# A change to a kernel

A Trainium2 kernel in raw Bass. Each change is traced through the code before it is run; then its result is given, and at the end why.

## The inputs

From the reference program:

~~~python
D_MODEL = 1024
BATCH = 1
SEQ = 256
DEPTH = 2
CTX_LEN = 256
GRID_W = 64
D_MIX = D_MODEL
DIFF_HEADS = 4
DIFF_HEAD_DIM = 32
DIFF_V_DIM = 2 * DIFF_HEAD_DIM
DIFF_WIDTH = DIFF_HEADS * DIFF_V_DIM
HGRN_HEADS = 4
HGRN_K = 128
HGRN_V = 128
HGRN_WIDTH = HGRN_HEADS * HGRN_V
HGRN_CHUNK = 32
SWA_Q_HEADS = 4
SWA_KV_HEADS = 2
SWA_GROUP = SWA_Q_HEADS // SWA_KV_HEADS
SWA_HEAD_DIM = 64
SWA_WIDTH = SWA_Q_HEADS * SWA_HEAD_DIM
WINDOW = 128
Q_BLOCK = 128
D_FF = 2816
N_EXPERTS = 8
TOP_K = 2
ROPE_BASE = 10000.0
NORM_EPS = 1e-6
IN_SIZES = (DIFF_WIDTH,) * 3 + (HGRN_WIDTH,) * 5 + (SWA_WIDTH, SWA_KV_HEADS * SWA_HEAD_DIM, SWA_KV_HEADS * SWA_HEAD_DIM)
D_IN = sum(IN_SIZES)
N_DENSE = (DEPTH + 1) // 2
N_MOE = DEPTH // 2
F32 = jnp.float32
kernel_name = 'hymba_style_diffusion_hybrid_trunk'
_drawn_inputs = setup_inputs
def setup_inputs(seed: int = 0) -> dict:
    key = jax.random.key(seed)
    ks = jax.random.split(key, 24)
    nrm = lambda k, shape, s: jax.random.normal(k, shape, F32) * s
    gain = lambda k, shape: 1.0 + 0.02 * jax.random.normal(k, shape, F32)
    return {
        'x': nrm(ks[0], (BATCH, SEQ, D_MODEL), 1.0),
        'c': nrm(ks[1], (BATCH, D_MODEL), 1.0),
        'ctx': nrm(ks[2], (BATCH, CTX_LEN, D_MODEL), 1.0),
        'c_ctx': nrm(ks[3], (D_MODEL,), 1.0),
        'ada_w': nrm(ks[4], (DEPTH, D_MODEL, 6 * D_MODEL), 0.5 * D_MODEL ** -0.5),
        'ada_b': nrm(ks[5], (DEPTH, 6 * D_MODEL), 0.02),
        'norm_mix_g': gain(ks[6], (DEPTH, D_MODEL)),
        'norm_ffn_g': gain(ks[7], (DEPTH, D_MODEL)),
        'w_in': nrm(ks[8], (DEPTH, D_MODEL, D_IN), D_MODEL ** -0.5),
        'w_out': nrm(ks[9], (DEPTH, D_MIX, D_MODEL), D_MIX ** -0.5),
        'diff_qk_norm_g': gain(ks[10], (DEPTH, 2, DIFF_HEAD_DIM)),
        'diff_lambda': nrm(ks[11], (DEPTH, 4, DIFF_HEAD_DIM), 0.1),
        'diff_subln_g': gain(ks[12], (DEPTH, DIFF_V_DIM)),
        'hgrn_lb_logits': nrm(ks[13], (2, DEPTH, HGRN_WIDTH), 0.5),
        'hgrn_norm_g': gain(ks[14], (DEPTH, HGRN_V)),
        'swa_qk_norm_g': gain(ks[15], (DEPTH, 2, SWA_HEAD_DIM)),
        'swa_sink': nrm(ks[16], (DEPTH, SWA_Q_HEADS), 0.5),
        'ffn_w1': nrm(ks[17], (N_DENSE, D_MODEL, D_FF), D_MODEL ** -0.5),
        'ffn_w3': nrm(ks[18], (N_DENSE, D_MODEL, D_FF), D_MODEL ** -0.5),
        'ffn_w2': nrm(ks[19], (N_DENSE, D_FF, D_MODEL), D_FF ** -0.5),
        'moe_router': nrm(ks[20], (N_MOE, D_MODEL, N_EXPERTS), D_MODEL ** -0.5),
        'moe_w1': nrm(ks[21], (N_MOE, N_EXPERTS, D_MODEL, D_FF), D_MODEL ** -0.5),
        'moe_w3': nrm(ks[22], (N_MOE, N_EXPERTS, D_MODEL, D_FF), D_MODEL ** -0.5),
        'moe_w2': nrm(ks[23], (N_MOE, N_EXPERTS, D_FF, D_MODEL), D_FF ** -0.5),
    }
def setup_inputs(seed=0):
    import zlib
    import numpy as np
    out = dict(_drawn_inputs(seed))
    spreads = {}
    factors = {'norm_mix_g': 6.389,
     'norm_ffn_g': 3.872,
     'diff_qk_norm_g': 8.0,
     'diff_lambda': 2.712,
     'diff_subln_g': 50.52,
     'hgrn_lb_logits': 8.0,
     'hgrn_norm_g': 6.904,
     'swa_qk_norm_g': 8.0,
     'swa_sink': 8.0}
    for name, (base, spread) in spreads.items():
        noise = np.random.default_rng([zlib.crc32(name.encode()), seed]).standard_normal(out[name].shape)
        drawn = base * np.exp(spread * noise) if base else spread * noise
        out[name] = jnp.asarray(drawn.astype(out[name].dtype))
    for name, factor in factors.items():
        out[name] = (out[name] * factor).astype(out[name].dtype)
    return out
~~~

## The kernel

This version passes the check below. Parts that the changes do not touch are left out, as marked.

~~~python
from contextlib import ExitStack
import math
import numpy as np
import concourse.bass as bass
import concourse.mybir as mybir
F32 = mybir.dt.float32
U8 = mybir.dt.uint8
BF16 = mybir.dt.bfloat16
I32 = mybir.dt.int32
ALU = mybir.AluOpType
ACT = mybir.ActivationFunctionType
AX = mybir.AxisListType
P = 128
D = 1024
KC = D // P
NT = 4
CTX_TILES, LAT_TILES = (0, 1), (2, 3)
DEPTH = 2
D_IN = 3840
D_FF = 2816
FC = D_FF // P
N_EXP = 8
EPS = 1e-6
GRID_W = 64
WINDOW = 128
NH = 4
C_AQK, C_AV, C_BQ, C_BI, C_BFF, C_BFB, C_BG, C_C = 0, 512, 768, 1280, 1792, 2304, 2816, 3328
LEVELS = [1, 2, 4, 8, 16, 32, 64]
FT = [(0, 512), (512, 512), (1024, 512), (1536, 512), (2048, 512), (2560, 256)]
K_ID, K_TRI, K_ONE, K_IOTA, K_C32, K_S32, K_C64, K_S64, K_SWA, K_REV, K_SELT, K_E12, K_SEL8 = range(13)
K_WIDTH = {K_ID: 128, K_TRI: 128, K_ONE: 128, K_IOTA: 128, K_C32: 64, K_S32: 64, K_C64: 128,
           K_S64: 128, K_SWA: 256, K_REV: 16, K_SELT: 256, K_E12: 24, K_SEL8: 8}
K_AT = {k: sum(K_WIDTH[j] for j in range(k)) for k in K_WIDTH}
K_ALL = sum(K_WIDTH.values())
def constants():
    k = np.zeros((P, K_ALL), np.float32)
    def put(name, a):
        a = np.asarray(a, np.float32)
        k[:a.shape[0], K_AT[name]:K_AT[name] + a.shape[1]] = a
# ... lines 40 to 62 left out
    put(K_REV, np.broadcast_to(np.tile(8.0 - np.arange(8), 2), (P, 16)))
# ... lines 64 to 77 left out
def bc(ap, axis, n):
    ap = ap.unsqueeze(axis)
    shape = list(ap.shape)
    shape[axis] = n
    return ap.to_broadcast(shape)
def trunk(nc, t):
    ctx = ExitStack()
    with ctx:
        def sb(name, shape, dt=F32):
            return ctx.enter_context(nc.sbuf_tensor(name, shape, dt))
        sems = {}
        def S(name):
            if name not in sems:
                sems[name] = ctx.enter_context(nc.semaphore(name))
            return sems[name]
        X = sb("X", [P, NT, D])
        GATE = sb("GATE", [P, 2, 2, D])
        K = sb("K", [P, K_ALL])
        BYTES = sb("BYTES", [P, 1792], U8)
        M8 = BYTES[:, 0:len(LEVELS) * P].rearrange("p (n t) -> p n t", t=P)
        ARENA = sb("ARENA", [P, 161 * 256])
        MT = sb("MT", [P, DEPTH, 6, KC, 2])
        SC = sb("SC", [P, KC, 32])
        VECS = sb("VECS", [P, 48])
        GMIX = VECS[:, 0:16].rearrange("p (l k) -> p l k", l=DEPTH)
        GFFN = VECS[:, 16:32].rearrange("p (l k) -> p l k", l=DEPTH)
        LBL = VECS[:, 32:48].rearrange("p (d l h) -> p d l h", d=2, l=DEPTH)
        QKG = sb("QKG", [P, DEPTH, 2, 32])
        SUBG = sb("SUBG", [P, DEPTH, 64])
        HNG = sb("HNG", [P, DEPTH, 128])
        SQKG = sb("SQKG", [P, DEPTH, 2, 64])
        SINK = sb("SINK", [P, DEPTH, NH])
        NSINK = sb("NSINK", [P, DEPTH, NH])
        LBT = sb("LBT", [P, 6, 2, NH])
        LAM = sb("LAM", [P, DEPTH, 6])
        ROUT = sb("ROUT", [P, KC, N_EXP])
        NEGH = sb("NEGH", [P, 64])
        STAT = sb("STAT", [P, 3, 96])
        PS = ctx.enter_context(nc.psum_tensor("PS", [P, 8, 512], F32))
        def B(i):
            return PS[:, i, :]
        def kc(name, w=None):
            return K[:, K_AT[name]:K_AT[name] + (w or K_WIDTH[name])]
        ident = kc(K_ID)
        def A(at, *shape):
            n = int(np.prod(shape))
            a = int(at * 256)
            v = ARENA[:, a:a + n]
            names = "abcde"[:len(shape)]
            if len(shape) == 1:
                return v
            return v.rearrange(f"p ({' '.join(names)}) -> p {' '.join(names)}", **dict(zip(names[1:], shape[1:])))
        ST = A(100, NH, 512)
        Q = A(16, NH, 512)
        QP = [A(32, NH, 512), A(24, NH, 512)]
        KE = [A(40, NH, 512), A(48, NH, 512)]
        FG = [A(56, NH, 512), A(64, NH, 512)]
        TB = [A(108, 1024), A(112, 1024)]
        KEX = A(116, NH, 512)
        SST = A(56, 3, 2, NH, P)
        KDT = A(68, 2, NH, P)
        V = A(72, NT, 512)
        G = A(80, NT, 512)
        AQK = A(88, NT, 512)
        AV = A(96, NT, 256)
        CQKV = A(100, NT, 512)
        MIXAC = A(88, NT, 512)
        MIXB = A(16, NT, 512)
        XN = A(24, NT, D)
        HT = A(0, KC, 512)
        TMP = A(108, NT, 512)
        TMP2 = A(116, NT, 512)
        QKT = A(108, 4, 512)
        CT = A(116, 3, 512)
        AST = A(122, 6, 32, 2)
        EX = A(24, 4, 2, 512)
        AT = A(124, 2, 512)
        SQ = A(124, NT, 256)
        SQJ = A(40, NT, 512)
        SQX = [A(0, NT, D), A(93, NT, D), A(93, NT, D), A(20, NT, D)]
        LAMV = A(68, DEPTH, 4, 32)
        ROWS = A(57, P)
        MASKF = A(60, len(LEVELS) * P)
        YT = A(24, 2, 512)
        ADAB = [A(124, 512), A(101, 512)]
        MROW = [A(126, 512), A(103, 512)]
        def parts(at, kib, *shape):
            v = ARENA[:, 256 * at:256 * (at + kib)].bitcast(BF16).rearrange(
                "p (h a b) -> p h a b", h=2, b=shape[-1])
            return v[:, 0], v[:, 1]
        ACTH, ACTL = parts(16, 44, FC, 512)
        HTH, HTL = parts(113, 16, KC, 512)
        MTH, MTL = parts(0, 16, KC, 512)
        WSPLIT = [parts(61 + 16 * i, 16, KC, 512) for i in range(2)]
        HSPLIT = [parts(145 + 8 * i, 8, KC // 2, 512) for i in range(2)]
        UT = A(93, 4, 512)
        FTMP = A(61, 8, 512)
        in_layer0 = {
            "proj_mm": 8 * NT, "proj_act": 5 * NT, "proj_dve": 3 * NT,
            "qk_sq": 2, "qk_ss": 2, "qk_ms": 2, "qk_rstd": 2, "qk_x": 1 + NT, "qk_gained": 4, "qk_turned": 12,
            "qk_rotated": 4,
            "s_kt": 6, "s_kd": 6, "s_kv": 6, "s_st": 6 * NH, "s_o": NT, "s_sq": NT * NH, "t_tp": 7,
            "t_act": 4, "t_dve": 3, "dp_x": NT, "o_gated": 2 * NT,
            "o_added": 2 * NT, "out_mm": 2 * NT}
        for p in range(2):
            in_layer0.update({f"h{p}_mm": 1 + len(LEVELS), f"h{p}_taken": 1 + len(LEVELS), f"h{p}_keys": 2 * len(LEVELS)})
            for d in range(2):
                in_layer0.update({f"h{d}{p}_qp": 1, f"h{d}{p}_upd": 3 * len(LEVELS)})
        for step in ("s", "mx", "nb", "exp", "r", "ratio", "p", "pt", "at", "pv", "o"):
            in_layer0["a_" + step] = 2 * NH * NT
        def since(L, name):
            return L * in_layer0[name]
        RAW_AT = {"R0": A(129, KC, 512), "R1": A(145, KC, 512), "E0": A(40, KC, 512), "E1": A(72, KC, 512),
                  "E2": A(24, KC, 512),
                  "H0": A(129, KC // 2, 512), "H1": A(137, KC // 2, 512)}
        BLOCKS = {"R0": (0, 1), "R1": (2, 3), "E0": (4,), "E1": (5,), "E2": (6,), "H0": (0,), "H1": (1,)}
        free = {6: ("norm_tp", KC)}
        loads = {place: 0 for place in RAW_AT}
        slot_users = {"W": [], "H": []}
        items = {}
        def rows_of(v):
            return v.rearrange("p k n -> p (k n)").rearrange("p (c n) -> p c n", n=D)
        def item(key, place, pieces, used, split=False, part=lambda v: v):
            loads[place] += 16 * len(pieces)
            it = dict(place=place, full=loads[place], raw=part(RAW_AT[place]),
                      place_free=sorted({free[b] for b in BLOCKS[place] if b in free}),
                      loads=[(ada_view(RAW_AT[place]) if where == "ada" else
                              RAW_AT[place][:, :, where] if where else rows_of(part(RAW_AT[place])), src)
                             for where, src in pieces])
            items[key] = it
            for b in BLOCKS[place]:
# ... lines 209 to 221 left out
        def cols(w, a, n):
            return w.rearrange("(k p) n -> p k n", p=P)[:, :, a:a + n]
        def proj_units(L):
            out = []
            lat = LAT_TILES if L == DEPTH - 1 else range(NT)
            for key, kind, c0, w, eng in (
                    ("aqk", "N", C_AQK, 512, "dve"), ("c", "N", C_C, 512, "dve"),
                    ("bff", "T", C_BFF, 512, "act"), ("bfb", "T", C_BFB, 512, "act"),
                    ("bq", "T", C_BQ, 512, "act"), ("av", "N", C_AV, 256, "dve"),
                    ("bi", "N", C_BI, 512, "act"), ("bg", "N", C_BG, 512, "act")):
                for u in (lat if key == "bg" else range(4)):
                    out.append((key, u, kind, c0, w, eng))
            return out
        def ada_view(v):
            return v.rearrange("p k n -> p (k n)").rearrange("p (k n) -> p k n", n=2048)
        def ada_item(L, j, place):
            i, kk = divmod(j, 4)
            src = t["ada_w"][L].rearrange("(k p) n -> p k n", p=P)[:, 2 * kk:2 * kk + 2, 2048 * i:2048 * i + 2048]
            item(("ada", L, j), place, [("ada", src)], ("ada_mm", 12 * L + j + 1))
        SPLIT_ITEMS = [(w, n) for n in range(len(FT)) for w in ("w1", "w3")] + [("w2", n) for n in range(6)]
        ADA_CHUNKS = {40 * (j + 1) // 12: j for j in range(12)}
        FFN_LOADS = [(4 * (m - 2) + 1, 0, key) for m, key in enumerate(SPLIT_ITEMS)]
        FFN_LOADS += [(0 if j == 0 else 40 * j // 12, 1, ("ada", 1, j)) for j in range(12)]
        FFN_LOADS = [key for _, _, key in sorted(FFN_LOADS, key=lambda load: load[:2])]
        for L in range(DEPTH):
# ... lines 247 to 286 left out
        def raw_full(eng, key):
            it = items[key]
            eng.wait_ge(S(f"ring_full_{it['place']}"), it["full"])
            return it["raw"]
        def act_split(act, key):
            it, raw = items[key], raw_full(act, key)
            if it["slot_free"]:
                act.wait_ge(S(it["slot_free"][0]), it["slot_free"][1])
            act.activation(it["hi"], raw, ACT.Copy).then_inc(S("split_hi"), 1)
        def dve_split(dve, key):
            it = items[key]
            dve.wait_ge(S("split_hi"), it["number"])
            dve.tensor_tensor(it["lo"], it["raw"], it["hi"], ALU.subtract).then_inc(S("split_lo"), 1)
        def pe_parts(pe, key):
            it = items[key]
            pe.wait_ge(S("split_lo"), it["number"])
            return it["hi"], it["lo"]
        def gate(L, which, r):
            return GATE[:, which, r, :] if L == 0 else GATE[:, 0, 1 - which, :]
        ENG = ("pe", "act", "dve", "pool")
        stage_count = {e: 0 for e in ENG}
        def stage_end(eng, me):
            eng.drain().then_inc(S(f"{me}_stage_done"), 1)
            stage_count[me] += 1
            for other in ENG:
                if other != me:
                    eng.wait_ge(S(f"{other}_stage_done"), stage_count[me])
        def rng(L):
            return (0, 1) if L < DEPTH - 1 else (1,)
        def tiles(L):
            return range(NT) if L < DEPTH - 1 else LAT_TILES
        block = ctx.enter_context(nc.Block())
        ADA_ACC = 7
        def ada_steps(L, i):
            turned = [("turned", 0, 0)]
            if i == 0:
                return turned
            return turned + [("gate", 2 * (i - 1) + half, r) for half in range(2) for r in rng(L)]
        def ada_bank(L, i):
            return 7 if (L, i) in ((0, 1), (0, 2)) else 6
        ada_first, count = {}, 0
        for L in range(DEPTH):
# ... lines 329 to 331 left out
        def ada_end(L, i):
            return ada_first[L, i] + len(ada_steps(L, i))
# ... lines 334 to 353 left out
        def act_ada_row(act, L, i):
            act.wait_ge(S("ada_mm"), 12 * L + 4 * i + 4)
            if 3 * L + i >= 1:
                act.wait_ge(S("ada_spread"), ada_first[L, i])
            act.activation(MROW[L], B(ADA_ACC), ACT.Copy).then_inc(S("ada_row"), 1)
        def pe_ada_spread(pe, L, i, step):
            kind, g, r = ada_steps(L, i)[step]
# ... lines 361 to 373 left out
        def dve_ada_cp(dve, L, i, step):
            kind, g, r = ada_steps(L, i)[step]
            b = ada_bank(L, i)
            dve.wait_ge(S("ada_spread"), ada_first[L, i] + step + 1)
            if kind == "gate":
                half = g % 2
                dve.tensor_copy(gate(L, i - 1, r)[:, 512 * half:512 * half + 512], B(b)).then_inc(S("ada_cp"), 1)
                return
            src = B(b)[:, 0:32].rearrange("p (c m h r) -> p m h c r", c=4, m=2, h=2)
            for m in {0: (0, 1), 1: (3,), 2: (4,)}[i]:
                ins = dve.tensor_copy(MT[:, L, m, :, :].rearrange("p (h c) r -> p h c r", h=2), src[:, m % 2])
            ins.then_inc(S("ada_cp"), 1)
        def dve_ada_gain(dve, L, m):
            g = {1: GMIX, 4: GFFN}[m]
            dve.wait_ge(S("ada_cp"), ada_first[L, 0 if m == 1 else 2] + 1)
            dve.scalar_tensor_tensor(out=MT[:, L, m, :, :], in0=MT[:, L, m, :, :], scalar=1.0, in1=bc(g[:, L, :], 2, 2),
                                     op0=ALU.add, op1=ALU.mult).then_inc(S("ada_gained"), 1)
        def norm_tiles(L, which):
            return list(range(NT)) if which == 0 else list(tiles(L))
        def act_squares(act, v):
            L, which = divmod(v, 2)
            tt = norm_tiles(L, which)
            for j, x in enumerate(tt):
                if v == 0 and x % 2 == 0:
                    act.wait_ge(S("ctx_loaded" if x == 0 else "x_loaded"), 16)
                if v == 2:
                    act.wait_ge(S("ffn_added"), 2 * x + 2)
                if which == 1:
                    act.wait_ge(S("o_added"), since(L, "o_added") + len(tt) + j + 1)
                act.activation(SQX[v][:, x, :], X[:, x, :], ACT.Square,
                               accum_out=STAT[:, 0, x:x + 1]).then_inc(S("norm_ss"), 1)
        def turn_bank(v, k):
            return (0, 1, 2, 3, 5, 0, 1, 2)[k] if v == 0 else k % 4
# ... lines 407 to 423 left out
        def pool_norm(pool, v):
            n, (L, which) = "norm_", divmod(v, 2)
            tt = norm_tiles(L, which)
            a, b = tt[0], tt[-1] + 1
            pool.wait_ge(S(n + "ss"), 4 * v + len(tt))
            if v == 0:
                pool.wait_ge(S("filled"), 2)
            pool.tensor_scalar(STAT[:, 1, a:b], STAT[:, 0, a:b], 1.0 / D, EPS, ALU.mult, ALU.add).then_inc(S(n + "ms"), 1)
            pool.wait_ge(S(n + "ms"), v + 1)
            pool.tensor_tensor(STAT[:, 2, a:b], STAT[:, 1, a:b], NEGH[:, 0:b - a], ALU.pow).then_inc(S(n + "rstd"), 1)
# ... lines 434 to 467 left out
        FIRST = 6 * NT
        FILL_BANKS = (7, 6)
        def proj_places(L):
            seen = {"act": 0, "dve": 0}
            for n, (key, u, kind, c0, w, eng) in enumerate(proj_units(L)):
                i = seen[eng]
                seen[eng] += 1
                bank = FILL_BANKS[(n - FIRST) % 2] if n >= FIRST else i % 4 if eng == "act" else 4 + i % 3
                yield key, u, kind, w, eng, bank, i
        ADA_IN_PROJ = {}
        for j in range(4, 12):
            ADA_IN_PROJ.setdefault((2, 3, 4, 5, 8, 9, 10, 11)[j - 4], []).append(("mm", j))
        for i, at in ((1, (6, 6, 6, 7, 7)), (2, (16, 16, 17, 17, 18))):
            for step in range(5):
                ADA_IN_PROJ.setdefault(at[step], []).append(("spread", i, step))
        def proj_part(L, key, u, w):
            late = L == DEPTH - 1 and (key == "bq" or key in ("aqk", "c") and u in CTX_TILES)
            return slice(256, 512) if late else slice(0, 512 if key in ("bff", "bfb", "bq") else w)
        def pe_proj_mm(pe, L, n, k):
            key, u, kind, w, eng, bank, i = list(proj_places(L))[n]
            slot, part = items[key, L]["raw"], proj_part(L, key, u, w)
            if kind == "T":
                mm = pe.matmul(B(bank)[:, part], slot[:, k, P * u:P * u + P], HT[:, k, part], start=k == 0, stop=k == KC - 1)
            else:
                mm = pe.matmul(B(bank)[:, part], HT[:, k, P * u:P * u + P], slot[:, k, part], start=k == 0, stop=k == KC - 1)
            if k == KC - 1:
                mm.then_inc(S("proj_mm"), 1)
# ... lines 495 to 508 left out
        def gate_units(L):
            return len(proj_units(L)) - FIRST - NT
        def pe_proj_fill(pe, L, step):
            j, k = divmod(step, KC)
            if k == 0:
                key, u, kind, w, eng, bank, i = list(proj_places(L))[FIRST + j]
                if key == "bi" and u == 0 or key == "bg" and u == proj_units(L)[-1][1] - (NT if L == 0 else 2) + 1:
                    raw_full(pe, (key, L))
                if j == 1:
                    pe.wait_ge(S("t_act"), since(L, "t_act") + 4)
                if j >= 2:
                    pe.wait_ge(S("proj_act"), since(L, "proj_act") + i - 1)
            pe_proj_mm(pe, L, FIRST + j, k)
        def act_proj_one(act, L, n):
            key, u, kind, w, eng, bank, i = list(proj_places(L))[n]
            act.wait_ge(S("proj_mm"), since(L, "proj_mm") + n + 1)
            if key == "bq":
                part = proj_part(L, key, u, w)
                act.activation(Q[:, u, part], B(bank)[:, part], ACT.Silu).then_inc(S("proj_act"), 1)
            elif key in ("bi", "bg"):
                act.activation((V if key == "bi" else G)[:, u, :], B(bank),
                               ACT.Copy if key == "bi" else ACT.Silu).then_inc(S("proj_act"), 1)
            else:
                d = 0 if key == "bff" else 1
                act.activation(FG[d][:, u, :], B(bank), ACT.Sigmoid)
                act.activation(KE[d][:, u, :], B(bank), ACT.Sigmoid, scale=-1.0).then_inc(S("proj_act"), 1)
        def act_proj_first(act, L):
            if L == 0:
                act_ada_row(act, 0, 1)
            for n in range(2 * NT, 5 * NT):
                if L == 0 and n == 3 * NT:
                    act_ada_row(act, 0, 2)
                act_proj_one(act, L, n)
        def dve_proj_one(dve, L, n):
            key, u, kind, w, eng, bank, i = list(proj_places(L))[n]
            part = proj_part(L, key, u, w)
            dve.wait_ge(S("proj_mm"), since(L, "proj_mm") + n + 1)
            dve.tensor_copy({"aqk": AQK, "c": CQKV, "av": AV}[key][:, u, part], B(bank)[:, part]).then_inc(S("proj_dve"), 1)
        def dve_proj_first(dve, L):
            for n in range(2 * NT):
# ... lines 549 to 589 left out
        def pool_qk(pool, L):
# ... lines 591 to 598 left out
            for x in LAT_TILES:
                for src, dim, g, kcos, ksin in ((AQK[:, x, :], 32, 16, K_C32, K_S32),
# ... lines 601 to 615 left out
                    pool.wait_ge(S(n + "turned"), since(L, n + "turned") + k)
                    pool.tensor_tensor(src, TMP[:, x, 0:w], TMP2[:, x, 0:w], ALU.add).then_inc(S(n + "rotated"), 1)
                    pool.wait_ge(S(n + "rotated"), since(L, n + "rotated") + k // 3)
        PAIRS = [slice(0, 2), slice(2, 4)]
        def first_query(L):
            return 256 if L == DEPTH - 1 else 0
        def dve_gates(dve, L):
            dve.wait_ge(S("proj_act"), since(L, "proj_act") + 2 * NH)
            for d in range(2):
                for h in range(NH):
                    dve.tensor_scalar(FG[d][:, h, :], FG[d][:, h, :], LBT[:, 5, d, h:h + 1], LBT[:, 4, d, h:h + 1],
                                      ALU.mult, ALU.add)
                    dve.tensor_scalar(KE[d][:, h, :], KE[d][:, h, :], LBT[:, 5, d, h:h + 1], None, ALU.mult)
        def hgrn_queries(eng, L, d, p):
            a = first_query(L)
            eng.tensor_tensor(QP[d][:, PAIRS[p], a:], Q[:, PAIRS[p], a:], FG[d][:, PAIRS[p], a:],
                              ALU.mult).then_inc(S(f"h{d}{p}_qp"), 1)
        def hgrn_double(eng, L, d, p, n_level):
            n, m, a = f"h{d}{p}_", LEVELS[n_level], first_query(L)
            def totals(level):
                flat = FG[d].rearrange("p a b -> p (a b)") if level % 2 == 0 else TB[d]
                w = NH * 512 // LEVELS[level] if level < len(LEVELS) else NH * NT
                return flat[:, w // 2 * p:w // 2 * (p + 1)]
            tv = totals(n_level).rearrange("p (g b h) -> p g b h", g=2, h=2)
            early, late = (0, 1) if d == 0 else (1, 0)
            qv = QP[d][:, PAIRS[p], a:].rearrange("p g (b h m) -> p g b h m", h=2, m=m)[:, :, :, late, :]
            kv = KE[d][:, PAIRS[p], :].rearrange("p g (b h m) -> p g b h m", h=2, m=m)[:, :, :, early, :]
            eng.wait_ge(S(f"h{p}_mm"), since(L, f"h{p}_mm") + n_level + 2)
            eng.wait_ge(S(n + "qp"), since(L, n + "qp") + 1)
            if n_level:
                eng.wait_ge(S(n + "upd"), since(L, n + "upd") + 3 * n_level)
            for g in range(2):
                qt = tv[:, g, a // (2 * m):, early]
                ins = eng.tensor_tensor(qv[:, g], qv[:, g], bc(qt, 2, m), ALU.mult)
            ins.then_inc(S(n + "upd"), 1)
            for g in range(2):
                ins = eng.tensor_tensor(kv[:, g], kv[:, g], bc(tv[:, g, :, late], 2, m), ALU.mult)
            ins.then_inc(S(n + "upd"), 1)
            new = totals(n_level + 1).rearrange("p (g b) -> p g b", g=2)
            eng.tensor_tensor(new, tv[:, :, :, 0], tv[:, :, :, 1], ALU.mult).then_inc(S(n + "upd"), 1)
        SIDE = NH * 512
        def crossed_queries(h, x, m):
            a = 256 * 24 + 512 * h + P * x
            v = ARENA[:, a:a + 2 * (SIDE + m)].rearrange("p (g w) -> p g w", g=2)[:, :, 0:P]
            return v.rearrange("p g (b two m) -> p b g two m", two=2, m=m)[:, :, :, 0, :]
        def act_cross_keys(act, L, n_level, p):
            a, m = first_query(L), LEVELS[n_level]
            if n_level:
                act.wait_ge(S(f"h{p}_mm"), since(L, f"h{p}_mm") + n_level + 1)
            for d in range(2):
                if n_level:
                    act.wait_ge(S(f"h{d}{p}_upd"), since(L, f"h{d}{p}_upd") + 3 * n_level)
                def halves(v):
                    return v[:, PAIRS[p], a:].rearrange("p g (b h m) -> p g b h m", h=2, m=m)[:, :, :, d, :]
                act.activation(halves(KEX), halves(KE[d]), ACT.Copy).then_inc(S(f"h{p}_keys"), 1)
        def level_bank(n_level, p):
            return 2 * ((2 * (n_level + 1) + p) % 3)
        def pe_levels(pe, L):
            ts = list(tiles(L))
            for n_level in range(-1, len(LEVELS)):
                for p in range(2):
                    if n_level >= 0:
                        for d in range(2):
                            n = f"h{d}{p}_"
                            if n_level == 0:
                                pe.wait_ge(S(n + "qp"), since(L, n + "qp") + 1)
                            else:
                                pe.wait_ge(S(n + "upd"), since(L, n + "upd") + 3 * n_level)
                        pe.wait_ge(S(f"h{p}_keys"), since(L, f"h{p}_keys") + 2 * n_level + 2)
                    at = 2 * (n_level + 1) + p
                    if at >= 3:
                        pe.wait_ge(S(f"h{1 - p}_taken"), since(L, f"h{1 - p}_taken") + (at - 3) // 2 + 1)
                    for h in range(2 * p, 2 * p + 2):
                        bank = B(level_bank(n_level, p) + h % 2)
                        for x in ts:
                            c = slice(P * x, P * x + P)
                            if n_level < 0:
                                pe.matmul(bank[:, c], KE[0][:, h, c], Q[:, h, c], start=True, stop=False)
                                mm = pe.matmul(bank[:, c], KE[1][:, h, c], Q[:, h, c], start=False, stop=True)
                                continue
                            mm = pe.matmul(bank[:, c], KEX[:, h, c], crossed_queries(h, x, LEVELS[n_level]), start=True, stop=True)
                    mm.then_inc(S(f"h{p}_mm"), 1)
                    w = KC * gate_units(L)
                    for step in range(w * at // 16, w * (at + 1) // 16):
                        pe_proj_fill(pe, L, KC * NT + step)
        def act_levels(act, L):
            taken = 0
            for n_level in range(len(LEVELS)):
                for p in range(2):
                    act_cross_keys(act, L, n_level, p)
                    done = KC * gate_units(L) * (2 * n_level + p + 1) // 16 // KC
                    while taken < done:
                        act_proj_one(act, L, FIRST + NT + taken)
                        taken += 1
            for j in range(taken, gate_units(L)):
                act_proj_one(act, L, FIRST + NT + j)
        def dve_take(dve, L, p, n_level):
            ts = list(tiles(L))
            a, nt = P * ts[0], len(ts)
            bank = level_bank(n_level, p)
            dve.wait_ge(S(f"h{p}_mm"), since(L, f"h{p}_mm") + n_level + 2)
            src = PS[:, bank:bank + 2, a:].rearrange("p g (x t) -> p g x t", t=P)
            dst = ST[:, PAIRS[p], a:].rearrange("p g (x t) -> p g x t", t=P)
            if n_level < 0:
                ins = dve.tensor_tensor(dst, src, bc(bc(ident, 1, nt), 1, 2), ALU.mult)
            else:
                dve.wait_ge(S(f"h{p}_taken"), since(L, f"h{p}_taken") + n_level + 1)
                ins = dve.copy_predicated(dst, bc(bc(M8[:, n_level, :], 1, nt), 1, 2), src)
            ins.then_inc(S(f"h{p}_taken"), 1)
        DVE_SIDES, POOL_SIDES = (0, 1), ()
        def dve_levels(dve, L):
            for p in range(2):
                for d in DVE_SIDES:
                    hgrn_queries(dve, L, d, p)
            for p in range(2):
                dve_take(dve, L, p, -1)
            for n_level in range(len(LEVELS)):
                for p in range(2):
                    for d in DVE_SIDES:
                        hgrn_double(dve, L, d, p, n_level)
                for p in range(2):
                    dve_take(dve, L, p, n_level)
        def pool_levels(pool, L):
            for p in range(2):
                for d in POOL_SIDES:
                    hgrn_queries(pool, L, d, p)
            for n_level in range(len(LEVELS)):
                for p in range(2):
                    for d in POOL_SIDES:
                        hgrn_double(pool, L, d, p, n_level)
        def pe_mix(pe, L):
            pe_norm(pe, L, 0)
            pe_proj_first(pe, L)
            pe_qkt(pe, L)
            pe_att(pe, L)
        def act_mix(act, L):
            act_norm(act, L, 0)
            act_proj_first(act, L)
            act_qkt(act, L)
            act_att(act, L)
        def dve_mix(dve, L):
            dve_norm(dve, L, 0)
            dve_proj_first(dve, L)
            dve_qkt(dve, L)
            dve_att(dve, L)
        ORDER = [(0, 1, 2, 3), (1, 0, 3, 2)]
        def pe_states(pe, L):
# ... lines 763 to 779 left out
            pe.wait_ge(S(n + "st"), since(L, n + "st") + 6 * NH)
            for j, x in enumerate(tiles(L)):
                c = slice(P * x, P * x + P)
                for h in range(NH):
                    o = B(j)[:, P * h:P * h + P]
                    v = V[:, x, P * h:P * h + P]
                    pairs = [(ST[:, h, c], v)]
                    for d in range(2):
                        i = ORDER[d].index(x)
# ... lines 789 to 793 left out
        def act_states(act, L):
            n = "s_"
            rows, nt = out_rows(L)
            for i in range(3):
                for d in range(2):
# ... lines 799 to 801 left out
                    act.activation(KDT[:, d, :, :], B(4 * (i % 2) + d).rearrange("p (h k) -> p h k", k=P),
                                   ACT.Copy).then_inc(S(n + "kd"), 1)
            for j in range(nt):
                act.wait_ge(S(n + "o"), since(L, n + "o") + j + 1)
# ... lines 806 to 833 left out
        def pool_states(pool, L):
            nt = out_rows(L)[1]
            for n, dim, a, ready in (("dp_", 64, 0, L + 1), ("s_", 128, 48, since(L, "s_sq") + NH * nt)):
                pool.wait_ge(S("dp_ss" if n == "dp_" else "s_sq"), ready)
                b = a + NH * nt
                pool.tensor_scalar(STAT[:, 1, a:b], STAT[:, 0, a:b], 1.0 / dim, EPS, ALU.mult, ALU.add).then_inc(S(n + "ms"), 1)
                pool.wait_ge(S(n + "ms"), L + 1)
                pool.tensor_tensor(STAT[:, 2, a:b], STAT[:, 1, a:b], NEGH[:, 0:b - a], ALU.pow).then_inc(S(n + "rstd"), 1)
        def out_rows(L):
            ts = list(tiles(L))
            return slice(ts[0], ts[-1] + 1), len(ts)
# ... lines 845 to 867 left out
        def units(L):
            return [(kind, h, x) for x in tiles(L) for h in range(NH) for kind in "DW"]
        def keys(x):
            return 256 if x in CTX_TILES else 512
        def pe_qkt(pe, L):
            n = "t_"
            pe.wait_ge(S("qk_rotated"), since(L, "qk_rotated") + 4)
            pe.wait_ge(S("proj_act"), since(L, "proj_act") + 3 * NT)
            pe.wait_ge(S("proj_dve"), since(L, "proj_dve") + 3 * NT)
            if L == 0:
                pe.wait_ge(S("ada_cp"), ada_end(0, 2))
            for b in range(7):
                for x in range(NT):
                    src = AQK[:, x, P * b:P * b + P] if b < 4 else CQKV[:, x, P * (b - 4):P * (b - 3)]
                    mm = pe.transpose(B(b)[:, P * x:P * x + P], src, ident)
                mm.then_inc(S(n + "tp"), 1)
        def act_qkt(act, L):
            for b in range(0, 7, 2):
                act.wait_ge(S("t_tp"), since(L, "t_tp") + b + 1)
                act.activation(QKT[:, b, :] if b < 4 else CT[:, b - 4, :], B(b), ACT.Copy).then_inc(S("t_act"), 1)
        def dve_qkt(dve, L):
            for b in range(1, 7, 2):
                dve.wait_ge(S("t_tp"), since(L, "t_tp") + b + 1)
                dve.tensor_copy(QKT[:, b, :] if b < 4 else CT[:, b - 4, :], B(b)).then_inc(S("t_dve"), 1)
        def fill_range(L, s):
            total, steps = KC * (NT - 1), len(units(L)) + 3
            return range(KC + total * s // steps, KC + total * (s + 1) // steps)
        def pe_att(pe, L):
# ... lines 896 to 900 left out
            for s in range(len(us) + 3):
# ... lines 902 to 923 left out
                if 2 <= s < len(us) + 2:
                    u = s - 2
                    pe.wait_ge(S(n + "p"), since(L, n + "p") + u + 1)
                    if u >= 1:
                        pe.wait_ge(S(n + "at"), since(L, n + "at") + u)
                    for k in range(keys(us[u][2]) // P):
                        mm = pe.transpose(B(4)[:, P * k:P * k + P], EX[:, u % 4, 0, P * k:P * k + P], ident)
                    mm.then_inc(S(n + "pt"), 1)
                if s >= 3:
                    u = s - 3
                    kind, h, x = us[u]
                    pe.wait_ge(S(n + "at"), since(L, n + "at") + u + 1)
                    if u >= 1:
                        pe.wait_ge(S(n + "o"), since(L, n + "o") + u)
# ... lines 938 to 942 left out
        def act_att(act, L):
            n, us = "a_", units(L)
            act_proj_one(act, L, FIRST)
            for s in range(len(us) + 3):
                if s < len(us):
# ... lines 948 to 957 left out
                    else:
                        act.activation(AST[:, 3, s, 0:1], SINK[:, L, h:h + 1], ACT.Exp, bias=AST[:, 1, s, 0:1])
                        ins = act.activation(EX[:, s % 4, 0, 0:nk], B(2 * (s % 2))[:, 0:nk], ACT.Exp, bias=AST[:, 1, s, 0:1],
                                             scale=64 ** -0.5, accum_out=AST[:, 2, s, 0:1])
                    ins.then_inc(S(n + "exp"), 1)
                for step in fill_range(L, s - 1) if s else ():
                    if step % KC == KC - 1:
                        act_proj_one(act, L, FIRST + step // KC)
                if 2 <= s < len(us) + 2:
# ... lines 967 to 969 left out
                    if u >= 2:
                        act.wait_ge(S(n + "pv"), since(L, n + "pv") + u - 1)
                    act.activation(AT[:, u % 2, 0:nk], B(4)[:, 0:nk], ACT.Copy).then_inc(S(n + "at"), 1)
            act_proj_one(act, L, FIRST + NT - 1)
        def dve_att(dve, L):
# ... lines 975 to 1018 left out
        def mix_block(x, k):
            if k in (2, 3, 4, 5):
                return MIXB[:, x, P * (k - 2):P * (k - 1)]
            c = P * k if k < 2 else P * (k - 4)
            return MIXAC[:, x, c:c + P]
# ... lines 1024 to 1045 left out
        def act_out(act, L):
            n, a = "o_", P * tiles(L)[0]
            for half in range(2):
                act_split(act, ("out", L, 0, half))
            for k in range(KC):
                act.wait_ge(S(n + "tp"), KC * L + k + 1)
                act.activation(MTH[:, k, a:], B(k % 4)[:, a:], ACT.Copy).then_inc(S(n + "mt_hi"), 1)
            for half in range(2):
                act_split(act, ("out", L, 1, half))
            act_squares(act, 2 * L + 1)
# ... lines 1056 to 1076 left out
        def ffn_chunks(key):
            m = SPLIT_ITEMS.index(key)
            return range(4 * m, 4 * m + FT[key[1]][1] // P)
# ... lines 1080 to 1090 left out
                    def y_block(c, x):
                        for n, (a, w) in enumerate(((ACTH, hi), (ACTH, lo), (ACTL, hi))):
                            for h in range(2):
                                at = D * (c - 4 * key[1]) + 512 * h
                                mm = pe.matmul(B(2 * x + h), a[:, c, P * x:P * x + P], w[:, at:at + 512],
                                               start=c == 0 and n == 0, stop=c == FC - 1 and n == 2)
                        return mm
# ... lines 1098 to 1137 left out
        def act_ffn(act):
            for k in range(KC):
                act.wait_ge(S("norm_ht_act" if k % 2 else "norm_ht_dve"), 8 + 2 * (k // 2 + 1))
                act.activation(HTH[:, k, :], HT[:, k, :], ACT.Copy).then_inc(S("in_hi"), 1)
            for key in SPLIT_ITEMS:
                if key != SPLIT_ITEMS[-1]:
# ... lines 1144 to 1146 left out
                for c, chunk in enumerate(ffn_chunks(key)):
# ... lines 1148 to 1155 left out
                    else:
                        act.wait_ge(S("ffn_act"), i + 1)
                        act.activation(ACTH[:, i, :], UT[:, i % 4, :], ACT.Copy).then_inc(S("ffn_hi"), 1)
            act_squares(act, 2)
        def dve_ffn(dve):
# ... lines 1161 to 1204 left out
        SLOTS = 96
        NPIECE, NSLOT = 24, 8
        HALF, HB = D_FF // 2, FC // 2
        RAW = [A(at, 3 * D) for at in (40, 52, 64, 76, 96, 108, 0, 12)]
        EARLY = 6
        WHI = [v.bitcast(BF16).rearrange("p (n two) -> p n two", two=2)[:, :, 1] for v in RAW]
        WLO = [A(at, 3 * D // 2).bitcast(BF16) for at in (24, 30, 88, 120, 126, 132, 138, 144)]
        UA = [A(150, HB * SLOTS), A(154.125, HB * SLOTS)]
        AEH = [v.bitcast(BF16).rearrange("p (n two) -> p n two", two=2)[:, :, 1] for v in UA]
        AEL = [A(158.25, HB * SLOTS // 2).bitcast(BF16), A(36, HB * SLOTS // 2).bitcast(BF16)]
        HEH, HEL = [A(at, KC * SLOTS // 2).bitcast(BF16).rearrange("p (k s) -> p k s", k=KC) for at in (38.0625, 94)]
        PG = [A(39.5625, SLOTS), A(95.5, SLOTS)]
        MOLD = BYTES
        PT = MOLD[:, 0:1024].bitcast(F32).rearrange("p (x s) -> p x s", x=2)
        PH = MOLD[:, 1024:1408].bitcast(BF16).rearrange("p (x s) -> p x s", x=2)
        XLP = GATE[:, 1, :, :].rearrange("p a n -> p (a n)").bitcast(BF16).rearrange("p (h x n) -> p h x n", h=2, x=2)
        XLH, XLL = XLP[:, 0], XLP[:, 1]
        YE = GATE[:, 0, 1, :]
        Y = X[:, 0:2, :]
        RT = A(16, 9, 2, N_EXP)
        RV = A(17, 8, 2)
        NROUNDS = 3
        NIT = NROUNDS * N_EXP + 1
        POS = sb("POS", [P, 2, NIT])
        GT = MOLD[:, 1408:1408 + 8 * NIT].bitcast(F32).rearrange("p (x n) -> p x n", x=2)
        CNT = MOLD[:, 1776:1792].bitcast(F32)
        NROUND = sb("NROUND", [P, 1], I32)
# ... lines 1232 to 1249 left out
        def dve_route(dve):
            step = [0]
            def then(ins):
                step[0] += 1
                ins.then_inc(S("r_step"), 1)
                dve.wait_ge(S("r_step"), step[0])
            dve.wait_ge(S("r_logits"), 1)
# ... lines 1257 to 1295 left out
        def act_route(act):
            act.wait_ge(S("r_sel"), 1)
            act.activation(RV[:, 5, :], RV[:, 4, :], ACT.Exp).then_inc(S("r_exp"), 1)
            act.wait_ge(S("r_rows"), 1)
            for j in range(4):
                act.activation(XLH[:, j // 2, 512 * (j % 2):512 * (j % 2) + 512], B(4 + j),
                               ACT.Copy).then_inc(S("r_high"), 1)
        UBANK, VBANK, YBANK, GBANK, TBANK = 0, 3, 6, 0, 2
        GROUPS = [(0, 4), (4, 8), (8, HB)]
        YBLOCKS = [(3 * j, 3 * j + 3) for j in range(6)] + [(18, 20), (20, 22)]
        USED, FULL = 20, 12
        def uv_bank(bank0, b):
            return B(bank0 + b // 4)[:, SLOTS * (b % 4):SLOTS * (b % 4) + SLOTS]
        def rounds(eng, body):
            n = eng.value_load(NROUND[0:1, 0:1], min_val=1, max_val=NROUNDS)
            with eng.Fori(0, n) as c:
                with eng.Fori(0, N_EXP) as e:
                    body(c * N_EXP + e, e)
        def piece_words(q):
            return 2 * HALF if q < 16 else D * (YBLOCKS[q - 16][1] - YBLOCKS[q - 16][0])
        def sp_slot_free(sp, i, q):
            if q < 8:
                sp.wait_ge(S("m_used"), USED * i + 13 + q)
            elif q % 4 == 3:
                sp.wait_ge(S("m_full"), FULL * i + 3 * (q // 4 - 1))
            else:
                sp.wait_ge(S("m_used"), USED * i + USED + 3 * (q // 4 - 2) + q % 4 + 1)
        def sp_piece(sp, i, e, q):
# ... lines 1324 to 1332 left out
            else:
# ... lines 1334 to 1336 left out
                dst = RAW[q % NSLOT][:, 0:D * (c1 - c0)].rearrange("p (c n) -> p c n", n=D)
            sp.dma_start(dst, src).then_inc(S(f"m_raw{q % NSLOT}"), 16)
        def sp_moe(sp):
            for other in ENG:
# ... lines 1341 to 1355 left out
        def pe_gather(pe, i):
            pe.wait_ge(S("m_onehot"), 2 * i + 2)
            for k in range(KC):
                for n, (part, x) in enumerate(((XLH, 0), (XLH, 1), (XLL, 0), (XLL, 1))):
                    mm = pe.matmul(B(GBANK + k // 4)[:, SLOTS * (k % 4):SLOTS * (k % 4) + SLOTS],
                                   part[:, x, P * k:P * k + P], PH[:, x, :], start=n == 0, stop=n == 3)
                if k % 4 == 3:
                    mm.then_inc(S("m_gathered"), 1)
        def pe_scatter(pe, x):
            for h in range(2):
                pe.matmul(B(YBANK + h), PT[0:SLOTS, x, :], YE[0:SLOTS, 512 * h:512 * h + 512], start=True,
                          stop=True).then_inc(S("m_scattered"), 1)
        def pe_moe_first(pe):
            pe.sem_inc(S("m_used"), NSLOT - EARLY)
            flat = PT.rearrange("p x s -> p (x s)")
            for h in range(2):
                for a in (0, 256):
                    pe.matmul(B(YBANK + h)[0:SLOTS, a:a + 256], PT[:, 0, 0:SLOTS], flat, start=True, stop=True)
            pe_gather(pe, 0)
# ... lines 1375 to 1440 left out
        def act_tokens(act, i):
            for h in range(2):
                act.wait_ge(S("m_gathered"), 2 * i + h + 1)
                act.activation(HEH[:, 4 * h:4 * h + 4, :], B(GBANK + h)[:, 0:4 * SLOTS].rearrange("p (k s) -> p k s", s=SLOTS),
                               ACT.Copy).then_inc(S("m_he_hi"), 1)
        def dve_tokens(dve, i):
            for h in range(2):
                dve.wait_ge(S("m_he_hi"), 2 * i + h + 1)
                dve.tensor_tensor(HEL[:, 4 * h:4 * h + 4, :], B(GBANK + h)[:, 0:4 * SLOTS].rearrange("p (k s) -> p k s", s=SLOTS),
                                  HEH[:, 4 * h:4 * h + 4, :], ALU.subtract).then_inc(S("m_he_lo"), 1)
        def dve_onehot(dve, i):
            for x in range(2):
                dve.tensor_scalar(PH[:, x, :], kc(K_IOTA, SLOTS), POS[:, x, bass.ds(i, 1)], None,
                                  ALU.is_equal).then_inc(S("m_onehot"), 1)
        def act_output(act):
            for h in range(2):
                act.activation(YE[0:SLOTS, 512 * h:512 * h + 512], B(YBANK + h)[0:SLOTS, :], ACT.Copy).then_inc(S("m_ye"), 1)
        def act_silu_u(act, i, half):
            for n, (b0, b1) in enumerate(GROUPS):
                act.wait_ge(S("m_full"), FULL * i + 6 * half + n + 1)
                act.activation(UA[half][:, SLOTS * b0:SLOTS * b1], B(UBANK + n)[:, 0:SLOTS * (b1 - b0)],
                               ACT.Silu).then_inc(S("m_u"), 1)
        def dve_add(dve, x, count):
            for h in range(2):
                dve.wait_ge(S("m_scattered"), count + h + 1)
                v = Y[:, x, 512 * h:512 * h + 512]
                dve.tensor_tensor(v, B(YBANK + h), v, ALU.add).then_inc(S("m_added"), 1)
        def dve_hidden(dve, i, half):
            for n, (b0, b1) in enumerate(GROUPS):
                dve.wait_ge(S("m_full"), FULL * i + 6 * half + 3 + n + 1)
                dve.wait_ge(S("m_u"), 6 * i + 3 * half + n + 1)
                v = UA[half][:, SLOTS * b0:SLOTS * b1]
                dve.tensor_tensor(v, B(VBANK + n)[:, 0:SLOTS * (b1 - b0)], v, ALU.mult).then_inc(S("m_hidden"), 1)
            dve.wait_ge(S("m_hidden"), 6 * i + 3 * half + 3)
            dve.tensor_tensor(AEL[half], UA[half], AEH[half], ALU.subtract).then_inc(S("m_ae_lo"), 1)
        def act_moe(act):
            def body(i, e):
                act.wait_ge(S("m_used"), USED * i + USED)
                act_output(act)
                act_silu_u(act, i, 0)
                act_silu_u(act, i, 1)
                act_tokens(act, i + 1)
            rounds(act, body)
            act.drain()
            n = act.value_load(NROUND[0:1, 0:1], min_val=1, max_val=NROUNDS)
            act.wait_ge(S("m_used"), n * (USED * N_EXP) + USED)
            act_output(act)
# ... lines 1488 to 1513 left out
        def pe_moe_last(pe):
            for x in range(2):
                for h in range(2):
                    pe.matmul(B(4 + 2 * x + h), PT[0:SLOTS, x, :], YE[0:SLOTS, 512 * h:512 * h + 512], start=True, stop=True)
        def dve_moe_last(dve):
            for j in range(4):
                v = Y[:, j // 2, 512 * (j % 2):512 * (j % 2) + 512]
                dve.tensor_tensor(v, B(4 + j), v, ALU.add).then_inc(S("y_added"), 1)
            dve.wait_ge(S("y_added"), 4)
        def dve_last(dve):
            dve.tensor_tensor(Y, Y, gate(1, 1, 1).unsqueeze(1).to_broadcast([P, 2, D]), ALU.mult).then_inc(S("y_gated"), 1)
            dve.wait_ge(S("y_gated"), 1)
            dve.tensor_tensor(X[:, 2:4, :], X[:, 2:4, :], Y, ALU.add).then_inc(S("x_done"), 1)
        SMALL = [(MASKF, t["masks"]),
# ... lines 1528 to 1534 left out
        ROW_LOADS = [(0, 8, t["c_ctx"].rearrange("(k p) -> k p", p=P)),
# ... lines 1536 to 1539 left out
        ROWS_BANK = 5
        def pe_rows(pe):
            pe.wait_ge(S("rows_loaded"), 16 * len(ROW_LOADS))
            pe.transpose(B(ROWS_BANK)[:, 0:64], ROWS[0:64, :], ident[0:64, 0:64]).then_inc(S("rows_turned"), 1)
        def dve_setup(dve):
            step = [0]
            def then(ins):
                step[0] += 1
                ins.then_inc(S("setup_step"), 1)
                dve.wait_ge(S("setup_step"), step[0])
            dve.wait_ge(S("rows_turned"), 1)
# ... lines 1551 to 1578 left out
        def dve_fill(dve):
            dve.memset(SC[:, :, :], 0.0).then_inc(S("filled"), 1)
            dve.memset(NEGH[:, :], -0.5).then_inc(S("filled"), 1)
        def act_load(act):
            for dst, src in SMALL:
                act.dma_start(dst, src, allow_slow_non_contiguous=True).then_inc(S("small_loaded"), 16)
        def act_silu_c(act):
            act.wait_ge(S("filled"), 1)
            act.wait_ge(S("vecs_copied"), 1)
            act.activation(SC[:, :, 0:2], B(ROWS_BANK)[:, 0:16].rearrange("p (r k) -> p k r", r=2),
                           ACT.Silu).then_inc(S("sc_ready"), 1)
        def act_setup(act):
            act.wait_ge(S("lb_ready"), 1)
            act.wait_ge(S("lam_ready"), 1)
            act.activation(LAM[:, :, 2:4], LAM[:, :, 0:2], ACT.Exp)
            act.activation(LBT[:, 1:3, :, :], LBT[:, 1:3, :, :], ACT.Exp).then_inc(S("setup_exp"), 1)
        FFN_STAGE = 4
        EARLY_STAGE = 8
        @block.sync
        def _(sp):
            for r0, r1, src in ROW_LOADS:
                sp.dma_start(ROWS[r0:r1, :], src).then_inc(S("rows_loaded"), 16)
            sp.dma_start(K[:, :], t["consts"]).then_inc(S("consts_loaded"), 16)
            sp.dma_start(X[:, 0:2, :], t["ctx"][0].rearrange("(a p) n -> p a n", p=P)).then_inc(S("ctx_loaded"), 16)
            sp.dma_start(X[:, 2:4, :], t["x"][0].rearrange("(a p) n -> p a n", p=P)).then_inc(S("x_loaded"), 16)
            for key, it in items.items():
                if key[0] == "ada" and key[2] == 0:
                    L = key[1]
# ... lines 1607 to 1613 left out
                for dst, src in it["loads"]:
                    sp.dma_start(dst, src).then_inc(S(f"ring_full_{it['place']}"), 16)
            sp_moe(sp)
            sp.wait_ge(S("x_done"), 1)
# ... lines 1618 to 1708 left out
_INS = ['x', 'c', 'ctx', 'c_ctx', 'ada_w', 'ada_b', 'norm_mix_g', 'norm_ffn_g', 'w_in', 'w_out',
        'diff_qk_norm_g', 'diff_lambda', 'diff_subln_g', 'hgrn_lb_logits', 'hgrn_norm_g',
        'swa_qk_norm_g', 'swa_sink', 'ffn_w1', 'ffn_w3', 'ffn_w2', 'moe_router', 'moe_w1', 'moe_w3', 'moe_w2']
def kernel(**inputs):
# ... lines 1713 to 1717 left out
    for name, a in [(n, inputs[n]) for n in _INS] + [("consts", k), ("masks", masks)]:
        a = np.ascontiguousarray(a)
        arrays["in_" + name] = a
        t[name] = nc.dram_tensor("in_" + name, a.shape, mybir.dt.from_np(a.dtype), kind="ExternalInput").ap()
    t["out"] = nc.dram_tensor("out_x", (1, 256, D), F32, kind="ExternalOutput").ap()
# ... lines 1723 to 1726 left out
~~~

## The check

Each version is built for the chip and then run in the instruction-level simulator with its race detector on. The run must end, and the outputs must be finite and agree with the reference within bounds. A version can fail by a data race, a semaphore race, a deadlock, NaN or inf, wrong values, a read of memory that it has not written, or a refusal by the build. The simulator fills memory that was never written with NaN and refuses most reads of bytes that still belong to an earlier tile. The race detector takes semaphore waits and drains, with what follows from them, as order. Queue order serves between TensorE's matmuls and transposes, except in the row-tile case below; on another engine it does not order a compute instruction's write after an earlier compute instruction's read, whatever the distance. It also counts as data races, when nothing orders them, two engines on one PSUM bank and 32-partition quadrant, reads included; two matmuls from different row tiles of one tiling mode into one bank and quadrant; and two Pool instructions in which different Q7 cores both read or both write the same 16 partitions, the cores being counted from each operand's start partition. A wait on an engine's compute instruction covers its earlier compute instructions. Most reads of SBUF or PSUM bytes last written under another tensor's name are refused, padding included.

## Change 1, to the kernel above

~~~diff
--- before.py
+++ after.py
@@ -180,7 +180,7 @@
             "t_act": 4, "t_dve": 3, "dp_x": NT, "o_gated": 2 * NT,
             "o_added": 2 * NT, "out_mm": 2 * NT}
         for p in range(2):
-            in_layer0.update({f"h{p}_mm": 1 + len(LEVELS), f"h{p}_taken": 1 + len(LEVELS), f"h{p}_keys": 2 * len(LEVELS)})
+            in_layer0.update({f"h{p}_mm": 1 + len(LEVELS), f"h{p}_taken": 1 + 5, f"h{p}_rect": len(LEVELS) - 5, f"h{p}_keys": 2 * len(LEVELS)})
             for d in range(2):
                 in_layer0.update({f"h{d}{p}_qp": 1, f"h{d}{p}_upd": 3 * len(LEVELS)})
         for step in ("s", "mx", "nb", "exp", "r", "ratio", "p", "pt", "at", "pv", "o"):
@@ -684,7 +684,11 @@
                         pe.wait_ge(S(f"h{p}_keys"), since(L, f"h{p}_keys") + 2 * n_level + 2)
                     at = 2 * (n_level + 1) + p
                     if at >= 3:
-                        pe.wait_ge(S(f"h{1 - p}_taken"), since(L, f"h{1 - p}_taken") + (at - 3) // 2 + 1)
+                        before = (at - 3) // 2 - 1
+                        if before < RECT:
+                            pe.wait_ge(S(f"h{1 - p}_taken"), since(L, f"h{1 - p}_taken") + before + 2)
+                        else:
+                            pe.wait_ge(S(f"h{1 - p}_rect"), since(L, f"h{1 - p}_rect") + before - RECT + 1)
                     for h in range(2 * p, 2 * p + 2):
                         bank = B(level_bank(n_level, p) + h % 2)
                         for x in ts:
@@ -702,11 +706,15 @@
             taken = 0
             for n_level in range(len(LEVELS)):
                 for p in range(2):
+                    if n_level > RECT:
+                        act_take(act, L, p, n_level - 1)
                     act_cross_keys(act, L, n_level, p)
                     done = KC * gate_units(L) * (2 * n_level + p + 1) // 16 // KC
                     while taken < done:
                         act_proj_one(act, L, FIRST + NT + taken)
                         taken += 1
+            for p in range(2):
+                act_take(act, L, p, len(LEVELS) - 1)
             for j in range(taken, gate_units(L)):
                 act_proj_one(act, L, FIRST + NT + j)
         def dve_take(dve, L, p, n_level):
@@ -722,6 +730,19 @@
                 dve.wait_ge(S(f"h{p}_taken"), since(L, f"h{p}_taken") + n_level + 1)
                 ins = dve.copy_predicated(dst, bc(bc(M8[:, n_level, :], 1, nt), 1, 2), src)
             ins.then_inc(S(f"h{p}_taken"), 1)
+        RECT = 5
+        def act_take(act, L, p, n_level):
+            ts, m = list(tiles(L)), LEVELS[n_level]
+            a = P * ts[0]
+            bank = level_bank(n_level, p)
+            act.wait_ge(S(f"h{p}_mm"), since(L, f"h{p}_mm") + n_level + 2)
+            act.wait_ge(S(f"h{p}_taken"), since(L, f"h{p}_taken") + 1)
+            for b in range(P // m):
+                s, t0 = slice(m * b, m * b + m), m * (b ^ 1)
+                src = PS[s, bank:bank + 2, a:].rearrange("p g (x t) -> p g x t", t=P)[:, :, :, t0:t0 + m]
+                dst = ST[s, PAIRS[p], a:].rearrange("p g (x t) -> p g x t", t=P)[:, :, :, t0:t0 + m]
+                ins = act.activation(dst, src, ACT.Copy)
+            ins.then_inc(S(f"h{p}_rect"), 1)
         DVE_SIDES, POOL_SIDES = (0, 1), ()
         def dve_levels(dve, L):
             for p in range(2):
@@ -734,7 +755,8 @@
                     for d in DVE_SIDES:
                         hgrn_double(dve, L, d, p, n_level)
                 for p in range(2):
-                    dve_take(dve, L, p, n_level)
+                    if n_level < RECT:
+                        dve_take(dve, L, p, n_level)
         def pool_levels(pool, L):
             for p in range(2):
                 for d in POOL_SIDES:
~~~

### Trace

1. The diff, hunk by hunk.
 - `in_layer0`: `h{p}_taken` drops from 8 to 6 per layer, and the new semaphore `h{p}_rect` gets 7 - 5 = 2.
 - `pe_levels`: the bank-reuse wait for `at >= 3` now picks `h{1-p}_taken` or `h{1-p}_rect`.
 - `act_levels`: `act_take` for level 5 goes before `act_cross_keys` of level 6. Level 6 is taken after the loop.
 - New `act_take`: Scalar copies from PSUM banks `bank`, `bank+1` into rectangles of `ST`.
 - `dve_levels`: `dve_take` runs only for levels below 5.

2. Counts. `dve_take` runs for n_level -1, 0..4, so there are 6 increments per p per layer. `act_take` runs for 5 and 6, giving 2. Both match the table, so `since(1, ...)` is 6 and 2.

3. Geometry. At level 5, m = 32 and `range(4)` gives s = 0:32, 32:64, 64:96, 96:128 with t0 = 32, 0, 96, 64. At level 6, m = 64 gives s = 0:64 with t0 = 64 and s = 64:128 with t0 = 0. These are the sibling blocks that the doubling structure crosses: key half d against the other half of the queries. The mask construction is left out. Starts are 0, 32, 64 and 96, and source and destination use the same partitions. The copy is fp32 PSUM to SBUF, which Scalar may do. `RECT` is assigned later in the body than `pe_levels`, but those functions are called only later still, from the block, so the name is bound.

4. Bank reuse on PE. The bank is `2*(at % 3)` and the previous user is at-3.
 - at=3 (p=1, level 0): before = 0 - 1 = -1, waits `h0_taken` >= 1. The old formula gave 0 + 1 = 1, the same.
 - at=12 (p=0, level 5): before = 4 - 1 = 3, waits `h1_taken` >= 5, the take of at=9.
 - at=13: before = 4, waits `h0_taken` >= 6, the take of at=10.
 - at=14: before = 4, waits `h1_taken` >= 6.
 - at=15: before = 5, waits `h0_rect` >= 1, the Scalar take of at=12.
 Every reuse inside `pe_levels` is guarded.

5. Can the new waits form a cycle? `act_take(0,5)` needs `h0_mm` >= 7 (at=12). That needs keys of level 5, which Scalar issued earlier, and `upd` >= 15. `act_take(1,5)` needs at=13, which needs `h0_taken` = 6 from Vector, and that needs only at=10. Then at=15 needs `h0_rect` = 1, already given. The projection units taken in between on layer 0 are min 28//8 = 3 after level 6, and PE has filled those. No cycle shows in the printed lines.

6. `ST` now has two writers. Vector's `copy_predicated(dst, ...)` has as dst `ST[:, PAIRS[p], a:]`, all partitions and all columns. Scalar writes sub-rectangles of the same range. Is `act_take(L,0,5)` ordered against Vector's `dve_take(L,0,4)`? Its own waits are `h0_mm` >= 7 and `h0_taken` >= 1. The second orders only the identity take of level -1.

7. Following `h0_mm` = 7 backwards, PE at at=12 has waited for:
 - `upd` >= 15 on h00 and h10: the doubles of level 4. In `dve_levels` the doubles of level 4 come before the takes of level 4, so this does not cover `dve_take(0,4)`.
 - `h0_keys` >= 12: Scalar's keys of level 5, which themselves wait for `h0_mm` >= 6 and `upd` >= 15.
 - `h1_taken` >= 5: `dve_take(1,3)`, which Vector issues before the doubles of level 4.
 - earlier, at=11: before = 8//2 - 1 = 3, `h0_taken` >= 5, level 3.
 So PE knows of `h0_taken` = 5 and not 6. Only at=13 waits for 6, after at=12 has already raised `h0_mm` to 7.

8. Could another Scalar wait ahead of `act_take(0,5)` cover it? The last are `act_cross_keys(5,1)`, with `h1_mm` >= 6 (at=11) and `upd` >= 15, and `act_proj_one`. On layer 0 done = 32*12//16//8 = 3, and unit 2 (steps 16..23) finishes in the fill after at=11. None passes at=12. `act_cross_keys(6,0)`, whose `upd` >= 18 would cover both level-4 takes, stands after `act_take(0,5)`.

9. Reverse direction: `dve_take(0,4)` waits `h0_mm` >= 6 and `h0_taken` >= 5, nothing from Scalar. The two writes are thus unordered both ways. They overlap in, for example, partitions 0:32, columns 32:64 of each tile in heads 0 and 1. The predicate leaves those elements alone if the masks are disjoint, so values would likely survive; but the destination access covers them. The old code placed a `h{p}_taken` wait between its predicated copies on one engine, in line with such overlap being counted.

10. p=1: `act_take(1,5)` comes after `act_cross_keys(6,0)`, whose `upd` >= 18 follows the level-4 takes on Vector. That one is ordered. The level 6 takes come later still.

11. PSUM readers. `act_take(0,5)` reads banks 0,1 while `dve_take(0,4)` reads 2,3 and `dve_take(1,4)` reads 4,5: no clash. After the loop, `act_take(1,6)` reads banks 0,1 and `act_take(0,6)` banks 4,5. The start of `pe_states`, with any waits before the transposes into `B(4*(i%2)+d)`, is left out. An untouched wait there for eight `h{p}_taken` would hang, and one that follows only Vector would miss Scalar's reads. Neither can be read here.

12. Weighing. The firm finding is the unordered pair on `ST`: Scalar's level 5 rectangle for p=0 against Vector's predicated copy of level 4 for p=0, on both layers. It is met before anything in `pe_states`. The remaining doubt is whether a predicated destination counts as a full write, and whether an unseen wait stops the run instead. The forecast is a reported data race.

Verdict before the run: it fails with a data race (chance of passing: 12 in 100).

### Result

The version failed with a data race.

~~~text
RaceCondition: Single-core race (core 0)
WRITE(ARENA) without proper synchronization with prior op WRITE(ARENA) which is DVE instruction #390, but this WRITE is only synchronized with DVE instructions through #389.
Prior Instruction I-17622 : DVE CopyPredicated wait:S[h0_taken]>=5 out=[dt.float32@ARENA_set+25600:[[41216, 128], [1, 1024]]] in=[dt.uint8@BYTES_set+512:[[1792, 128], [0, 2], [0, 4], [1, 128]], dt.float32@PS_set+1024:[[4096, 128], [1, 1024]]]  update:S[h0_taken]++1
Current Instruction I-15971 : ACT Activation wait:S[h0_taken]>=1 out=[dt.float32@ARENA_set+25632:[[41216, 32], [128, 8], [1, 32]]] in=[dt.float32@PS_set+32:[[4096, 32], [128, 8], [1, 32]], 0, 1, 0] func=ActivationFunctionType.Copy 
~~~

## Trying a fix

Steps 6 to 9 found it: DVE instruction #390 is `dve_take(0, 4)`; the ACT copy is `act_take(0, 5)`, waiting only `S[h0_taken]>=1`. It must wait for six takes. One ordered count, `h{p}_taken`, also gives later waits, including likely left-out ones (step 11), Scalar's completion.

~~~diff
--- before.py
+++ after.py
@@ -181,5 +181,5 @@
             "o_added": 2 * NT, "out_mm": 2 * NT}
         for p in range(2):
-            in_layer0.update({f"h{p}_mm": 1 + len(LEVELS), f"h{p}_taken": 1 + 5, f"h{p}_rect": len(LEVELS) - 5, f"h{p}_keys": 2 * len(LEVELS)})
+            in_layer0.update({f"h{p}_mm": 1 + len(LEVELS), f"h{p}_taken": 1 + len(LEVELS), f"h{p}_keys": 2 * len(LEVELS)})
             for d in range(2):
                 in_layer0.update({f"h{d}{p}_qp": 1, f"h{d}{p}_upd": 3 * len(LEVELS)})
@@ -685,9 +685,5 @@
                     at = 2 * (n_level + 1) + p
                     if at >= 3:
-                        before = (at - 3) // 2 - 1
-                        if before < RECT:
-                            pe.wait_ge(S(f"h{1 - p}_taken"), since(L, f"h{1 - p}_taken") + before + 2)
-                        else:
-                            pe.wait_ge(S(f"h{1 - p}_rect"), since(L, f"h{1 - p}_rect") + before - RECT + 1)
+                        pe.wait_ge(S(f"h{1 - p}_taken"), since(L, f"h{1 - p}_taken") + (at - 3) // 2 + 1)
                     for h in range(2 * p, 2 * p + 2):
                         bank = B(level_bank(n_level, p) + h % 2)
@@ -737,5 +733,5 @@
             bank = level_bank(n_level, p)
             act.wait_ge(S(f"h{p}_mm"), since(L, f"h{p}_mm") + n_level + 2)
-            act.wait_ge(S(f"h{p}_taken"), since(L, f"h{p}_taken") + 1)
+            act.wait_ge(S(f"h{p}_taken"), since(L, f"h{p}_taken") + n_level + 1)
             for b in range(P // m):
                 s, t0 = slice(m * b, m * b + m), m * (b ^ 1)
@@ -743,5 +739,5 @@
                 dst = ST[s, PAIRS[p], a:].rearrange("p g (x t) -> p g x t", t=P)[:, :, :, t0:t0 + m]
                 ins = act.activation(dst, src, ACT.Copy)
-            ins.then_inc(S(f"h{p}_rect"), 1)
+            ins.then_inc(S(f"h{p}_taken"), 1)
         DVE_SIDES, POOL_SIDES = (0, 1), ()
         def dve_levels(dve, L):
@@ -783,4 +779,6 @@
         ORDER = [(0, 1, 2, 3), (1, 0, 3, 2)]
         def pe_states(pe, L):
+            for p in range(2):
+                pe.wait_ge(S(f"h{p}_taken"), since(L, f"h{p}_taken") + 1 + len(LEVELS))
             n = "s_"
             for i in range(3):
~~~

Scalar now waits for six takes at level 5 and seven at level 6, so its writes follow Vector's and the shared increments form one chain. The totals are again eight per layer, and `pe_states` waits for both last copies before reusing `ST` and the banks. No cycle follows, since `dve_take(0, 4)` needs only level 4 matmuls. The remaining risks are left-out lines and the rectangles' match with the masks. Chance of passing: 85 in 100.

The patched version passed the check.

The run confirms that the longer wait in `act_take` clears the race by ordering the two reported writes, and both takes stay on Scalar; it was not run on a chip. It gives up the separate `h{p}_rect` count. That shared count and the wait at the top of `pe_states` were chosen partly on a guess at left-out lines, and no run tested either alone. At level 6 the seventh count is Scalar's own, on disjoint rectangles, so the data do not need that order.

## Why change 1 failed

The deciding rule is that overlapping destinations on two engines need an order even where one write is predicated; it comes from the message, which counts the whole output of the predicated copy. Before the change both writes were Vector's, and the `n_level + 1` count chained each take to the one before it. Harm on a chip is unclear, since the masks that decide which elements the predicated copy selects are left out.

The trace in hindsight. The forecast of the failure was right, by the true cause. Steps 6 to 9 decided it: the two waits of `act_take`, the backward walk from its matmul count, and the overlap.

Step 5 is false in "that needs only at=10". In Vector's queue `dve_take(0,4)` follows the level 4 doubling of p=1, which waits for `h1_mm` >= 6, at=11. There is still no cycle.

Step 12's doubt is settled: a predicated destination counts as a write. Step 11's doubt about `pe_states` stays open for the change as written, because the patched version restores eight `h{p}_taken` per layer and adds a wait there. Step 3 left the masks unproved; the pass supports the rectangles.

To carry over. When one writer of a shared SBUF tile moves to another engine, check that its wait, or an earlier wait in its queue, reaches the last earlier overlapping write on the old engine, predicated copies included. A wait on a matmul's semaphore covers the tensor engine's work up to that matmul and what its waits up to there covered, and nothing later on the other engine.
